# A change to a kernel

A Trainium2 kernel in Tile. Each change is traced through the code before it is run; then its result is given, and at the end why.

## The inputs

From the reference program:

~~~python
D_MODEL = 1024
BATCH = 1
SEQ = 256
DEPTH = 2
EPS = 1e-6
HEAD_DIM = 64
ATTN_PATTERNS = ((128, 1), (512, 4), (2048, 16))
N_ATTN_GROUPS = 3
HEADS_PER_GROUP = 8
N_ATTN_HEADS = N_ATTN_GROUPS * HEADS_PER_GROUP
ATTN_WIDTH = N_ATTN_HEADS * HEAD_DIM
ATTN_OUT_WIDTH = HEADS_PER_GROUP * HEAD_DIM
ROPE_THETA = 10000.0
SSD_WIDTH = 2 * D_MODEL
SSD_HEAD_DIM = 64
SSD_HEADS = SSD_WIDTH // SSD_HEAD_DIM
SSD_GROUPS = 8
SSD_HEADS_PER_GROUP = SSD_HEADS // SSD_GROUPS
SSD_STATE = 128
SSD_CHUNK = 128
SSD_CONV = 4
SSD_XBC_WIDTH = SSD_WIDTH + 2 * SSD_GROUPS * SSD_STATE
LRU_BLOCKS = 16
LRU_BLOCK_WIDTH = 80
LRU_WIDTH = LRU_BLOCKS * LRU_BLOCK_WIDTH
LRU_CONV = 4
LRU_C = 8.0
N_BRANCHES = 3
IN_SPLITS = (ATTN_WIDTH, ATTN_WIDTH, ATTN_WIDTH, SSD_WIDTH, SSD_XBC_WIDTH, SSD_HEADS,
             LRU_WIDTH, LRU_WIDTH, N_BRANCHES * D_MODEL)
IN_COLS = sum(IN_SPLITS)
MOE_GROUPS = 4
EXPERTS_PER_GROUP = 8
N_EXPERTS = MOE_GROUPS * EXPERTS_PER_GROUP
TOP_K = 2
~~~

The reference program's inputs, by name, type and shape:

~~~text
x: float32 [1, 256, 1024]
c: float32 [1, 1024]
positions: int32 [1, 256]
ada_w: float32 [2, 1024, 6144]
ada_b: float32 [2, 6144]
norm1_g: float32 [2, 1024]
norm2_g: float32 [2, 1024]
w_in: float32 [2, 1024, 16416]
ssd_conv_w: float32 [2, 4, 4096]
ssd_conv_b: float32 [2, 4096]
ssd_dt_bias: float32 [2, 32]
ssd_a_log: float32 [2, 32]
ssd_d: float32 [2, 32]
ssd_norm_g: float32 [2, 2048]
lru_conv_w: float32 [2, 4, 1280]
lru_conv_b: float32 [2, 1280]
lru_w_r: float32 [2, 16, 80, 80]
lru_b_r: float32 [2, 1280]
lru_w_i: float32 [2, 16, 80, 80]
lru_b_i: float32 [2, 1280]
lru_lambda: float32 [2, 1280]
w_br_attn: float32 [2, 512, 1024]
w_br_ssd: float32 [2, 2048, 1024]
w_br_lru: float32 [2, 1280, 1024]
w_out: float32 [2, 1024, 1024]
router_wg: float32 [2, 1024, 4]
router_bg: float32 [2, 4]
router_we: float32 [2, 1024, 4, 8]
router_be: float32 [2, 4, 8]
exp_w_gate: float32 [2, 32, 1024, 512]
exp_w_up: float32 [2, 32, 1024, 512]
exp_w_down: float32 [2, 32, 512, 1024]
final_g: float32 [1024]
~~~

## The kernel

This version passes the check below. Parts that the changes do not touch are left out, as marked.

~~~python
import math
from collections import deque
from contextlib import ExitStack, nullcontext
import numpy as np
import concourse.bass as bass
import concourse.tile as tile
from concourse import mybir
F32 = mybir.dt.float32
F32R = mybir.dt.float32r
I32 = mybir.dt.int32
AF = mybir.ActivationFunctionType
OP = mybir.AluOpType
AX = mybir.AxisListType
DEPTH = 2
EPS = 1e-6
NEG = -1e30
CAP = 64
N_PAGES, N_HALF = 42, 11
DENSE, BRANCH, OUT, MOE = (4, 8), (99, 9), (99, 4), (99, 0)
IF_AT, MOE_IF, MOE_CLAIM, MOE_LAST = 8, 6, 7, 3
LEAD, OUT_LEAD = 4, 3
Q0, K0, V0, Z0, X0, DT0, LG0, LX0, MG0 = 0, 1536, 3072, 4608, 6656, 10752, 10784, 12064, 13344
def _chunks():
    ch = []
    def put(kind, i, c0, n=512):
        ch.append((kind, i, [(c0, c0 + n)]))
    b0, c0 = X0 + 2048, X0 + 3072
    for s in range(2):
        put("B", s, b0 + 512 * s)
        put("C", s, c0 + 512 * s)
        put("X", 2 * s, X0 + 1024 * s)
        put("X", 2 * s + 1, X0 + 1024 * s + 512)
        for i in (2 * s, 2 * s + 1):
# ... lines 34 to 36 left out
    for hp in range(4):
        for kind, base in (("q", Q0), ("k", K0)):
            ch.append((kind, hp, [(base + (8 * g + 2 * hp + j) * 64 + 32 * e, base + (8 * g + 2 * hp + j) * 64 + 32 * e + 32)
                                  for e in range(2) for g in range(3) for j in range(2)]))
    for n in range(2):
        put("m", (n, 1), MG0 + 1024 + 512 * n)
    put("lx", 0, LX0)
    put("lx", 1, LX0 + 512)
    ch.append(("lxg", 0, [(LX0 + 1024, LX0 + 1280), (LG0, LG0 + 256)]))
    put("lg", 0, LG0 + 256)
    put("lg", 1, LG0 + 768)
# ... lines 48 to 51 left out
CHUNKS = _chunks()
CHUNK_W = [sum(hi - lo for lo, hi in pieces) for _, _, pieces in CHUNKS]
CHUNK_AT = [1024 * sum(CHUNK_W[:i]) for i in range(len(CHUNKS) + 1)]
def _straddles(i):
    return 0 < i < 10 and (128 * i) % 80 != 0
LRU_B = [0]
for _i in range(10):
    LRU_B.append(LRU_B[-1] + (4 if _straddles(_i) else 2))
_COLS = {}
_nc = 0
# ... lines 62 to 65 left out
NCOL = _nc
MODC = _COLS["cw"][0]
_CONST = {}
def _consts():
    i = np.arange(128)
    parts = []
    def put(name, a):
        off = sum(p.shape[1] for p in parts)
        _CONST[name] = (off, off + a.shape[1])
        parts.append(np.ascontiguousarray(a, dtype=np.float32))
    le = (i[:, None] <= i[None, :]).astype(np.float32)
    put("ident", np.eye(128))
# ... lines 78 to 88 left out
    for dil, win in ((1, 128), (4, 512), (16, 2048)):
        d = 128 + i[:, None] - np.arange(256)[None, :]
        masks.append(np.where((d >= 0) & (d <= win) & (d % dil == 0), 0.0, NEG))
    put("mask", np.concatenate(masks, axis=1))
    return np.concatenate(parts, axis=1)
CONSTS = _consts()
EARLY = _CONST["mask"][0]
def bc(ap, shape):
    return ap.to_broadcast(shape)
class Pages:
    def __init__(self, pool, n):
        self.pool, self.n, self.live, self.on_free = pool, n, 0, None
    def get(self, shape, dtype, name):
        assert self.live < self.n, name
        self.live += 1
        return self.pool.tile(shape, dtype, name=name, tag="page")
    def free(self, n=1):
        self.live -= n
        if self.on_free:
            self.on_free()
class Ring:
    def __init__(self, nc, pages, loads):
        self.nc, self.pages, self.loads = nc, pages, deque(loads)
        self.ready = deque()
        self.reserve = 0
        self.ahead = 8
        pages.on_free = self.pump
        self.on = False
    def start(self):
        self.on = True
        self.pump()
    def pump(self):
        while self.on and self.loads and len(self.ready) < self.ahead and self.pages.live < self.pages.n - self.reserve:
            self.issue()
    def issue(self):
        shape, src = self.loads.popleft()
        t = self.pages.get(shape, F32, "w")
        self.last = self.nc.sync.dma_start(t, src).ins
        self.ready.append(t)
    def take(self):
        if not self.ready:
            self.issue()
        t = self.ready.popleft()
        self.pump()
        return t
class Side:
    def __init__(self):
        self.clock, self.threads = 0, []
    def add(self, gen):
        self.threads.append([self.clock, gen])
    def tick(self, most=3):
        self.clock += 1
        n = 0
        for t in list(self.threads):
            if n >= most:
                break
            if t[0] <= self.clock:
                n += 1
                try:
                    t[0] = self.clock + next(t[1])
                except StopIteration:
                    self.threads.remove(t)
    def drain(self, keep=0):
        while len(self.threads) > keep:
            self.tick(99)
def trunk(tc, a, out):
    nc = tc.nc
    ctx = ExitStack()
    with ctx:
        cpool = ctx.enter_context(tc.tile_pool(name="const", bufs=1))
        small = ctx.enter_context(tc.tile_pool(name="small", bufs=1))
        ppool = ctx.enter_context(tc.tile_pool(name="pages", bufs=N_PAGES))
        psum = ctx.enter_context(tc.tile_pool(name="ps", bufs=1, space=bass.MemoryType.PSUM))
        Trunk(tc, nc, a, out, cpool, small, ppool, psum).run()
class Trunk:
    def __init__(self, tc, nc, a, out, cpool, small, ppool, psum):
        self.tc, self.nc, self.a, self.out = tc, nc, a, out
        self.cpool, self.small, self.psum = cpool, small, psum
        self.pages = Pages(ppool, N_PAGES)
        self.side = Side()
        self.table_op = None
    def const(self, name):
        lo, hi = _CONST[name]
        return self.cn[:, lo:hi]
    def col(self, l, name):
        lo, hi = _COLS[name]
        if lo < MODC:
            return self.modc[:, l, lo:hi]
        assert l == self.cols_of
        return self.cols[:, lo - MODC:hi - MODC]
    def k(self, shape, name, bufs=2, dtype=F32):
        return self.small.tile(shape, dtype, name=name, tag=name, bufs=bufs)
    def half(self, shape, name, dtype=F32):
        return self.small.tile(shape, dtype, name=name, tag="half", bufs=N_HALF)
    def warm(self, f, after):
        t = self.k([128, 1], "warm", 1)
        self.act(t, after, f, scale=0.0)
    def pm(self):
        t = self.psum.tile([128, 512], F32, name="pm", tag="pm", bufs=4)
        return t
    def ps(self):
        t = self.psum.tile([128, 512], F32, name="pside", tag="pside", bufs=4)
        return t
    def after(self, ins):
        return self.tc.issue_after(ins) if ins else nullcontext()
    def mm(self, o, l, r, start=True, stop=True):
        return self.nc.tensor.matmul(o, l, r, start=start, stop=stop, skip_group_check=True)
    def mm3(self, o, lh, ll, rh, rl, start, stop):
        self.mm(o, lh, rh, start, False)
        self.mm(o, lh, rl, False, False)
        self.mm(o, ll, rh, False, stop)
    def tr(self, o, i):
        self.nc.tensor.transpose(o, i, self.ident)
    def act(self, o, i, f, chain=False, **kw):
        if not chain and f in (AF.Copy, AF.Identity, AF.Square):
            self.nc.scalar.activation(out=o, in_=i, func=f, **kw)
            return
        with self.after(self.table_op):
            self.table_op = self.nc.scalar.activation(out=o, in_=i, func=f, **kw).ins
    def copy(self, o, i):
        self.nc.scalar.activation(out=o, in_=i, func=AF.Copy)
    def tt(self, o, x, y, op):
        self.nc.vector.tensor_tensor(out=o, in0=x, in1=y, op=op)
    def ts(self, o, x, s1, op0, s2=None, op1=None):
        if op1 is None:
            self.nc.vector.tensor_scalar(o, x, s1, None, op0=op0)
        else:
            self.nc.vector.tensor_scalar(o, x, s1, s2, op0=op0, op1=op1)
    def stt(self, o, x, s, y, op0, op1):
        self.nc.vector.scalar_tensor_tensor(out=o, in0=x, scalar=s, in1=y, op0=op0, op1=op1)
    def rmax(self, o, x):
        self.nc.vector.tensor_reduce(out=o, in_=x, axis=AX.X, op=OP.max)
    def rsum(self, o, x):
        self.nc.vector.tensor_reduce(out=o, in_=x, axis=AX.X, op=OP.add)
    def split_act(self, hi, lo, src):
        self.copy(hi, src)
        self.tt(lo, src, hi.bitcast(F32), OP.subtract)
    def run(self):
        nc, a = self.nc, self.a
        self.cn = self.cpool.tile([128, CONSTS.shape[1]], F32, name="cn")
        self.modc = self.cpool.tile([128, DEPTH, MODC], F32, name="modc")
        self.x = [self.pages.get([128, 1024], F32, f"x{b}") for b in range(2)]
        cT = self.cpool.tile([128, 8], F32, name="cT")
        pos = self.cpool.tile([128, 2], I32, name="pos")
        nc.scalar.dma_start(cT, a["c"])
        for b in range(2):
            nc.scalar.dma_start(self.x[b], a["x"][b * 128:(b + 1) * 128])
        nc.scalar.dma_start(self.modc, a["modc"])
        nc.scalar.dma_start(self.cn[:, 0:EARLY], a["consts"][:, 0:EARLY])
        nc.gpsimd.dma_start(pos, a["positions"])
        self.load_cols(0)
        self.ident = self.const("ident")
        self.eps = self.cpool.tile([128, 1], F32, name="eps")
        nc.vector.memset(self.eps, EPS)
        self.ler = self.cpool.tile([128, 128], F32R, name="ler")
        self.oner = self.cpool.tile([128, 1], F32R, name="oner")
        self.gtr = self.cpool.tile([128, 128], F32R, name="gtr")
        self.acol = [self.cpool.tile([128, 32], F32, name=f"acol{l}") for l in range(DEPTH)]
        ca = self.k([128, 8], "ca", 1)
        self.act(ca, cT, AF.Silu)
        self.c32 = self.cpool.tile([128, 8, 32], F32, name="c32")
        self.ca = ca
        jobs = self.jobs = [self.layer_jobs(l) for l in range(DEPTH)]
        loads = []
        for l in range(DEPTH):
            for phase in jobs[l]:
                loads += [j.loads[q] for j, q in phase if q is not None]
            loads += self.expert_loads(l)
        self.ring = Ring(nc, self.pages, loads)
        self.dense_claim()
        self.ring.reserve, self.ring.ahead = 6, 99
        self.ring.start()
        with self.after(self.ring.last):
            nc.sync.dma_start(self.cn[:, EARLY:], a["consts"][:, EARLY:])
        self.pos_in = pos
        for l in range(DEPTH):
            self.layer(l, jobs[l])
        self.final()
    def load_cols(self, l):
        self.cols = self.k([128, NCOL - MODC], "cols", 1)
        self.rows = self.k([128, 100], "rows", 1)
        self.nc.gpsimd.dma_start(self.cols, self.a["cols"][l])
        self.nc.gpsimd.dma_start(self.rows, self.a["rows"][l])
        self.cols_of = l
    def rope_tables(self, pos):
# ... lines 274 to 276 left out
        self.cos = self.cpool.tile([128, 2, 32], F32, name="cos")
        self.sin = self.cpool.tile([128, 2, 32], F32, name="sin")
        self.nsin = self.cpool.tile([128, 2, 32], F32, name="nsin")
        t = self.half([128, 2, 2, 32], "ang")
        ang, kk = t[:, 0], t[:, 1]
        for b in range(2):
# ... lines 283 to 289 left out
        for c in (c1, c2, c3):
            self.stt(ang, kk, -c, ang, OP.mult, OP.add)
        self.ts(ang, ang, math.pi - 1e-6, OP.min, -(math.pi - 1e-6), OP.max)
        self.act(self.sin, ang, AF.Sin)
        self.stt(kk, ang, -1.0, ang, OP.mult, OP.max)
        self.ts(kk, kk, -1.0, OP.mult, math.pi / 2, OP.add)
        self.act(self.cos, kk, AF.Sin)
        self.ts(self.nsin, self.sin, -1.0, OP.mult)
    def ada_job(self, l, n, kind, i):
        return Job(self, "ada", [([128, 2, 512], self.a["ada_w"][l, n, q]) for q in range(4)], (l, n, kind, i))
    def gate_page(self, l, i):
        g = self.gate[l, i] = self.pages.get([128, 1024], F32, "gate")
        src = self.a["ada_b"][l:l + 1, (2 + 3 * i) * 1024:(3 + 3 * i) * 1024]
        self.nc.gpsimd.dma_start(g, bass.AP(tensor=src.tensor, offset=src.offset, ap=[[0, 128], [1, 1024]]))
    def spread(self, p, row, start=True):
        self.mm(p, self.const("le")[0:1], row, start, True)
    def ada_finish(self, job):
        l, n, kind, i = job.arg
        co = self.half([128, 512], "cond")
        p = job.banks[0] if kind == "c" and l == self.l == 0 and i < 16 else self.ps()
        if kind == "g":
            self.copy(co, job.banks[0])
            if i % 2 == 0:
                self.gate_page(l, i // 2)
            g = self.gate[l, i // 2]
            o = g[:, (i % 2) * 512:(i % 2) * 512 + 512]
            self.mm(p, bc(self.const("sel"), [128, 128]), co)
# ... lines 317 to 328 left out
    def rstd(self, o, ss, n):
        self.act(o, ss, AF.Sqrt, scale=1.0 / n, bias=self.eps)
        self.nc.vector.reciprocal(o, o)
    def square(self, b, n, ss, junk):
        self.act(junk, self.x[b][:, 512 * n:512 * n + 512], AF.Square, accum_out=ss[:, n:n + 1])
        if n == 0:
            self.ts(ss[:, 0:1], ss[:, 0:1], 1.0 / 1024, OP.mult, EPS, OP.add)
    def rms(self, ss):
        r = self.k([128, 1], "rs", 4)
        self.act(r, ss[:, 1:2], AF.Sqrt, scale=1.0 / 1024, bias=ss[:, 0:1])
        self.nc.vector.reciprocal(r, r)
        return r
    def norm(self, b, junk):
        ss = self.k([128, 2], "ss", 4)
        for n in range(2):
            self.square(b, n, ss, junk[:, 512 * n:512 * n + 512])
        return self.rms(ss)
    def dense_claim(self):
        self.hT, self.hh, self.hl = [[self.pages.get([128, 4, 256], d, n) for h in range(2)]
                                     for n, d in (("hT", F32), ("hh", F32R), ("hl", F32R))]
    def dense_norm(self, l):
        self.dg = []
        for b in range(2):
            d = self.half([128, 128], "dg")
            self.ts(d, self.ident, self.norm(b, self.hh[b].rearrange("p k t -> p (k t)")), OP.mult)
            self.dg.append(d)
    def dense_x(self, h):
        for kp in (2 * h, 2 * h + 1):
            p = self.ps().rearrange("p (k t) -> p k t", k=2)
            for k in range(2):
                kc = 2 * kp + k
                for b in range(2):
                    self.mm(p[:, k, b * 128:(b + 1) * 128], self.x[b][:, kc * 128:(kc + 1) * 128], self.dg[b])
            self.dense_xT[kp] = p
    def dense_T(self, l, h):
        for i in range(2):
            s = slice(2 * i, 2 * i + 2)
            self.modulate(l, 0, 2 * h + i, self.dense_xT[2 * h + i])
            self.split_act(self.hh[h][:, s], self.hl[h][:, s], self.hT[h][:, s])
            self.prepare_to(2 * h + i + 1 if l else i + 1)
        self.pages.free()
    def modulate(self, l, which, kp, p):
        gs = self.acol[l][:, 16 * which:16 * which + 8]
        sh = self.acol[l][:, 16 * which + 8:16 * which + 16]
        for k in range(2):
            kc = 2 * kp + k
            o = self.hT[kc // 4][:, kc % 4]
            if k:
                self.act(o, p[:, k], AF.Identity, scale=gs[:, kc:kc + 1], bias=sh[:, kc:kc + 1])
            else:
                self.ts(o, p[:, k], gs[:, kc:kc + 1], OP.mult, sh[:, kc:kc + 1], OP.add)
    def x_T(self, kp, xn):
        p = self.ps().rearrange("p (k t) -> p k t", k=2)
        for k in range(2):
            kc = 2 * kp + k
            for b in range(2):
                self.tr(p[:, k, b * 128:(b + 1) * 128], xn[b][:, kc * 128:(kc + 1) * 128])
        return p
    def router_start(self, l):
        gs, sh = self.acol[l][:, 16:24], self.acol[l][:, 24:32]
        wr = self.k([128, 8, 36], "wr", 1)
        self.nc.gpsimd.dma_start(wr, self.a["w_router"][l])
        yield 1
        p = self.ps()
        for kc in range(8):
            self.mm(p[:, 0:36], bc(sh[:, kc:kc + 1], [128, 128]), wr[:, kc], kc == 0, kc == 7)
        self.rbias = self.k([128, 36], "rbias", 1)
        self.tt(self.rbias, p[:, 0:36], self.rows[:, 64:100], OP.add)
        self.tt(wr, wr, bc(gs[:, :, None], [128, 8, 36]), OP.mult)
        self.wr = wr
    def logits(self, n):
        if n == 0:
            self.lbank = self.pm()
        for kp in (2 * n, 2 * n + 1):
            p = self.x_T(kp, self.x)
            o = self.half([128, 2, 256], "xT")
            self.copy(o[:, 0], p[:, 0])
            self.nc.vector.tensor_copy(o[:, 1], p[:, 1])
            for k in range(2):
                kc = 2 * kp + k
                for b in range(2):
                    self.mm(self.lbank[:, b * 36:b * 36 + 36], o[:, k, b * 128:(b + 1) * 128], self.wr[:, kc], kc + b == 0, kc == 7)
    def layer_jobs(self, l):
# ... lines 412 to 436 left out
        loads = []
# ... lines 438 to 445 left out
        B, C, X = ([(j, q) for q in range(4)] for j in (main[0], main[1], main[2]))
# ... lines 447 to 459 left out
        self.ring.ahead, self.ring.reserve = DENSE
# ... lines 461 to 463 left out
    def layer(self, l, phases):
# ... lines 465 to 467 left out
        if l == 0:
            self.gate = {}
            E = mybir.EngineType
# ... lines 471 to 478 left out
        self.ring.ahead, self.ring.reserve = DENSE
# ... lines 480 to 483 left out
    def begin(self, jobs, lead=LEAD):
        self.seq, self.split_to = jobs, 0
        self.prepare_to(lead)
    def prepare_to(self, n):
        while self.split_to < min(n, len(self.seq)):
            j, q = self.seq[self.split_to]
            if q is not None:
                j.prepare(q)
            self.split_to += 1
# ... lines 493 to 530 left out
    def layer_start(self, l):
        self.xbc, self.yT, self.merged, self.rot = {}, {}, {}, {}
        self.lx, self.lg, self.vt = {}, {}, {}
        self.attn_left = 4
        self.ssd_done, self.rz = 0, None
        self.dt = None
    def dt_start(self, l, bank):
        t = self.half([128, 256], "dtT")
        self.copy(t, bank[:, 0:256])
        self.side.add(self.dt_part(l, t))
# ... lines 541 to 558 left out
        av = self.av = self.k([128, 2, 32], "av", 2)
# ... lines 560 to 569 left out
    def chunk_done(self, job):
        l, kind, i = job.arg
        B = job.banks
# ... lines 573 to 583 left out
        elif kind in ("q", "k"):
# ... lines 585 to 594 left out
        elif kind in ("lx", "lxg", "lg"):
# ... lines 596 to 622 left out
    def conv(self, o, src, w, b):
        self.act(o, src, AF.Identity, scale=w[:, 3:4], bias=b)
        for s in (1, 2, 3):
            self.stt(o[:, s:], src[:, :256 - s], w[:, 3 - s:4 - s], o[:, s:], OP.mult, OP.add)
    def rope(self, src, b):
        o = self.half([128, 6, 2, 32], "rot")
        t = self.half([128, 6, 2, 32], "rott")
        s4 = src[:, 0:384].rearrange("p (e h f) -> p e h f", e=2, h=6)
        self.tt(o.rearrange("p h e f -> p e h f"), s4, bc(self.cos[:, b][:, None, None, :], [128, 2, 6, 32]), OP.mult)
        self.tt(t[:, :, 0], s4[:, 1], bc(self.nsin[:, b][:, None, :], [128, 6, 32]), OP.mult)
        self.tt(t[:, :, 1], s4[:, 0], bc(self.sin[:, b][:, None, :], [128, 6, 32]), OP.mult)
        self.tt(o, o, t, OP.add)
        return o
    def attn_pair(self, l, hp):
        yield 1
        T = {}
# ... lines 639 to 652 left out
        sl = [slice(64 * j, 64 * j + 64) for j in range(2)]
# ... lines 654 to 674 left out
        P = [[Pa[:, j], Pb[j]] for j in range(2)]
# ... lines 676 to 685 left out
        py = self.ps()
# ... lines 687 to 707 left out
    def ssd_groups(self, l, groups):
        yield 1
        while self.dt is None:
            yield 1
        for g in groups:
            yield from self.ssd_group(l, g)
        self.pages.free(2)
    def ssd_group(self, l, g):
        Bt = self.xbc["B", g // 4][:, g % 4]
        Ct = self.xbc["C", g // 4][:, g % 4]
        X = self.xbc["X", g // 2]
# ... lines 719 to 721 left out
        R = []
# ... lines 723 to 726 left out
        L = self.pages.get([128, 2, 4, 128], F32, "L")
        D = self.pages.get([128, 1024], F32, "D")
# ... lines 729 to 749 left out
        E = D[:, 768:1024].rearrange("p (j t) -> p j t", j=2)
# ... lines 751 to 808 left out
    def third(self, u, name, dtype=F32):
        return self.pages.get([128, 4, 256], dtype, name) if u < 2 else self.half([128, 2, 256], name, dtype)
# ... lines 811 to 814 left out
        def x(i):
            return self.lx[i // 4][:, i % 4]
        def done(i):
            p = self.lp.pop(i)
            r, ig = self.lr[i // 4][:, i % 4], self.li[i // 4][:, i % 4]
            self.act(r, p[:, 0], AF.Sigmoid, bias=self.col(l, "lbr")[:, i:i + 1])
            self.act(ig, p[:, 1], AF.Sigmoid, bias=self.col(l, "lbi")[:, i:i + 1])
            self.act(self.lt[i // 4][:, i % 4], r, AF.Tanh, scale=self.k8[:, 0, i:i + 1])
            self.tt(ig, ig, x(i), OP.mult)
# ... lines 824 to 840 left out
    def lru(self, l):
# ... lines 842 to 860 left out
        for u in range(3):
# ... lines 862 to 865 left out
            hi, lo = self.third(u, "ylh", F32R), self.third(u, "yll", F32R)
            self.copy(hi, tp[u])
            yield 1
            self.tt(lo, tp[u], hi.bitcast(F32), OP.subtract)
            his.append(hi)
            los.append(lo)
            if u < 2:
                self.pages.free(4)
        self.yT[2] = (his, los)
    def wait(self, b):
        while b not in self.yT:
            self.side.tick(99)
        return self.yT[b]
    def branch_done(self, job):
        l, n, b = job.arg
        B = job.banks
        while self.rz is None:
            self.side.tick(99)
        if n not in self.merged:
            self.merged[n] = self.pages.get([128, 2, 512], F32, "mg")
        mg = self.merged[n]
        for t in range(2):
            if b == 1:
                self.stt(mg[:, t], B[t], self.rz[:, t:t + 1], self.sg[:, t], OP.mult, OP.mult)
            else:
                self.tt(self.sg[:, t], B[t], self.sg[:, t], OP.mult)
                self.tt(mg[:, t], mg[:, t], self.sg[:, t], OP.add)
        self.pages.free()
        if n == 1:
            self.pages.free(2 * min(len(self.yT[b][0]), 2 if b == 2 else 4))
        if b == 2:
            hi = self.pages.get([128, 4, 256], F32R, "mgh")
            lo = self.pages.get([128, 4, 256], F32R, "mgl")
            for u in range(2):
                p = self.ps()
                for t in range(2):
                    for bb in range(2):
                        kc = 2 * u + t
                        self.tr(p[:, t * 256 + bb * 128:t * 256 + bb * 128 + 128], mg[:, bb, kc * 128:(kc + 1) * 128])
                p3 = p.rearrange("p (t f) -> p t f", t=2)
                self.split_act(hi[:, 2 * u:2 * u + 2], lo[:, 2 * u:2 * u + 2], p3)
            self.pages.free()
            self.yT[3 + n] = ([hi], [lo])
            if n == 1:
                self.warm(AF.Sqrt, mg[:, 1, 0:1])
                self.pages.free(4)
    def out_half(self, job, n):
        g = self.gate[job.arg[0], 0]
        sl = slice(512 * n, 512 * n + 512)
        for b in range(2):
            t = self.half([128, 512], "ot")
            self.tt(t, job.banks[2 * n + b], g[:, sl], OP.mult)
            self.tt(self.x[b][:, sl], self.x[b][:, sl], t, OP.add)
        if n == 0:
            self.ss = [self.k([128, 2], "ss", 4) for b in range(2)]
        for b in range(2):
            self.square(b, n, self.ss[b], self.half([128, 512], "sq"))
        self.logits(n)
    def out_done(self, job):
        self.out_half(job, 1)
        self.pages.free(5)
    def expert_loads(self, l):
        a, out = self.a, []
        for i in range(16):
            for w, nq in (("exp_g", 4), ("exp_u", 4), ("exp_d", 4)):
                for q in range(nq):
                    for e in (2 * i, 2 * i + 1):
                        out.append(([128, 2, 512], a[w][l, e, q]))
        return out
    def route(self, l, r):
        nc = self.nc
        R = self.half([128, 8, 64], "route")
        W, self.pos, self.wo = (R[:, i].rearrange("p (b e) -> p b e", b=2) for i in range(3))
        self.W = W
        le = R[:, 3].rearrange("p (b g e) -> p b g e", b=2, g=4)
        o1, o2, lx = (R[:, i].rearrange("p (g e) -> p g e", e=8) for i in range(4, 7))
        gl = self.k([128, 2, 4], "rgl", 1)
        for o, lo, hi in ((gl, 0, 4), (le.rearrange("p b g e -> p b (g e)"), 4, 36)):
            for b in range(2):
                self.stt(o[:, b], self.lbank[:, 36 * b + lo:36 * b + hi], r[b], self.rbias[:, lo:hi], OP.mult, OP.add)
        le = le.rearrange("p b g e -> p (b g) e")
        m = self.k([128, 2, 1], "rm", 1)
        oh = self.k([128, 2, 4], "roh", 1)
        eg = self.k([128, 2, 4], "reg", 1)
        pg = self.k([128, 2, 1], "rpg", 1)
        m1 = self.k([128, 8, 1], "rm1", 1)
        m2 = self.k([128, 8, 1], "rm2", 1)
        def first_max(o, x, mx, wts, r, n):
            t = self.k([128, r, 1], f"rfm{r}", 2)
            self.rmax(mx, x)
            yield
            self.tt(o, x, bc(mx, [128, r, n]), OP.is_equal)
            yield
            self.tt(o, o, bc(wts[:, None, :], [128, r, n]), OP.mult)
            yield
            self.rmax(t, o)
            yield
            self.tt(o, o, bc(t, [128, r, n]), OP.is_equal)
            yield
        def experts():
            yield from first_max(o1, le, m1, self.const("w8"), 8, 8)
            self.stt(lx, o1, -3e38, le, OP.mult, OP.add)
            yield
            yield from first_max(o2, lx, m2, self.const("w8"), 8, 8)
        def groups():
            yield from first_max(oh, gl, m, self.const("w4"), 2, 4)
            self.tt(eg, gl, bc(m, [128, 2, 4]), OP.subtract)
            yield
            self.act(eg, eg, AF.Exp)
            yield
            self.rsum(pg, eg)
            yield
        both = [experts(), groups()]
        while both:
            for g in list(both):
                if next(g, both) is both:
                    both.remove(g)
        r4 = lambda ap: ap.rearrange("p (b g) e -> p b g e", b=2)
        A = self.k([128, 2, 4, 8], "rA", 1, F32R)
        self.tt(lx, o1, o2, OP.add)
        self.tt(A, r4(lx), bc(oh[:, :, :, None], [128, 2, 4, 8]), OP.mult)
        Af = A.rearrange("p b g e -> p (b g e)")
        p2, p3 = self.ps(), self.ps()
# ... lines 989 to 1012 left out
        def rest():
            self.stt(self.wo, self.pos, float(CAP) + 0.5, W, OP.is_gt, OP.mult)
            self.rmax(mf, p3[:, 0:32])
            nc.vector.tensor_copy(self.most, mf)
        return rest
    def moe(self, l):
        nc, ring, pages = self.nc, self.ring, self.pages
# ... lines 1020 to 1031 left out
        def gather(j):
            S = self.half([128, 2, 4, 64], "S", F32R)
# ... lines 1034 to 1036 left out
            for kp in range(4):
# ... lines 1038 to 1042 left out
                for k in range(2):
                    kc = 2 * kp + k
                    o = xe[kc // 4][:, kc % 4]
                    if k % 2:
                        self.act(o, p[:, k], AF.Identity, scale=gs[:, kc:kc + 1], bias=sh[:, kc:kc + 1])
                    else:
                        self.ts(o, p[:, k], gs[:, kc:kc + 1], OP.mult, sh[:, kc:kc + 1], OP.add)
            st[j] = [xe, S]
        def ways_back(j):
            Sf = st[j][1].bitcast(F32)
            p = self.ps()
            for i in range(2):
                for b in range(2):
                    self.tr(p[:, (2 * i + b) * 128:(2 * i + b) * 128 + 128], Sf[:, b, 2 * i:2 * i + 2].rearrange("p e s -> p (e s)"))
            ST = self.half([128, 2, 2, 128], "ST", F32R)
            nc.vector.tensor_copy(ST.rearrange("p i b t -> p (i b t)"), p)
# ... lines 1059 to 1067 left out
        def up_part(i):
# ... lines 1069 to 1071 left out
            for w in range(2):
                p = self.pm()
                for q in range(4):
                    wa, wb = ring.take(), ring.take()
                    for k in range(2):
                        kc = 2 * q + k
                        for e, wt in ((0, wa), (1, wb)):
                            self.mm(p[64 * e:64 * e + 64], xe[kc // 4][:, kc % 4, s0 + 64 * e:s0 + 64 * e + 64], wt[:, k], kc == 0, kc == 7)
                    pages.free(2)
                pb.append(p)
            av = self.half([128, 512], "ea")
            self.act(av, pb[0], AF.Silu)
            self.tt(av, av, pb[1], OP.mult)
            return av
        def turn(av):
            p = self.ps()
            for k in range(4):
                self.tr(p[:, k * 128:(k + 1) * 128], av[:, k * 128:(k + 1) * 128])
            aT = self.half([128, 4, 128], "eaT")
            self.copy(aT.rearrange("p k s -> p (k s)"), p)
            return aT
        def down_part(i, aT, last=False):
            yh, yl = ye
            ws = st[i // 2][2][:, i % 2:i % 2 + 1]
            for n in range(2):
                p = self.pm()
                for q in range(2):
                    wa, wb = ring.take(), ring.take()
                    for k in range(2):
                        kc = 2 * q + k
                        for e, wt in ((0, wa), (1, wb)):
                            self.mm(p[64 * e:64 * e + 64], aT[:, kc, 64 * e:64 * e + 64], wt[:, k], kc == 0, kc == 3)
                    pages.free(2)
                sl = slice(512 * n, 512 * n + 512)
                yt = self.half([128, 512], "yt")
                self.stt(yt, p, ws, g2[:, sl], OP.mult, OP.mult)
                self.split_act(yh[:, sl], yl[:, sl], yt)
                if last:
                    combine(i, n)
        def combine(i, n):
            ST = st[i // 2][1]
            sl = slice(512 * n, 512 * n + 512)
            for b in range(2):
                p = self.ps()
                self.mm(p, ST[:, i % 2, b], ye[0][:, sl], True, False)
                self.mm(p, ST[:, i % 2, b], ye[1][:, sl], False, True)
                self.tt(self.x[b][:, sl], self.x[b][:, sl], p, OP.add)
        xe = [pages.get([128, 4, 256], F32, "xe") for h in range(2)]
        ye = [pages.get([128, 1024], F32R, n) for n in ("yeh", "yel")]
        gather(0)
        ring.ahead, ring.reserve = MOE
        ring.pump()
        rest()
        for i in range(16):
            if i == IF_AT - 1:
                ring.reserve = MOE_IF
            if i == IF_AT:
                self.table_op = None
                self.overflow(l)
                self.table_op = None
                ring.reserve = MOE[1]
            if i == 13:
                ring.reserve = MOE_CLAIM
            av = up_part(i)
            if i == 15:
                self.warm(AF.Sqrt, av[:, 0:1])
            if i:
                for n in range(2):
                    combine(i - 1, n)
            aT = turn(av)
            if i % 2 == 0:
                ways_back(i // 2)
            elif i + 1 < 16:
                gather(i // 2 + 1)
            if i == 14 and l + 1 == DEPTH:
                self.final_gain()
            if i == 14 and l + 1 < DEPTH:
                self.dense_claim()
            if i == 14:
                ring.reserve = MOE_LAST
            if i == 2 and l + 1 < DEPTH:
                self.load_cols(l + 1)
            down_part(i, aT, i == 15)
            if i == 15 and l + 1 < DEPTH:
                self.begin(self.jobs[l + 1][-1], 2)
        pages.free(9)
    def overflow(self, l):
        nc, tc, a = self.nc, self.tc, self.a
        flag = nc.values_load(self.most[0:1, 0:1], min_val=0, max_val=256)
        with tc.If(flag > CAP):
            hT = self.hT = [self.pages.get([128, 4, 256], F32, "hT") for h in range(2)]
            ow = [self.pages.get([128, 2, 512], F32, "ow") for q in range(4)]
            for kp in range(4):
                p = self.ps().rearrange("p (k t) -> p k t", k=2)
                for k in range(2):
                    fs = slice((2 * kp + k) * 128, (2 * kp + k) * 128 + 128)
                    for b in range(2):
                        for i, part in enumerate((self.xnh, self.xnl)):
                            self.mm(p[:, k, b * 128:(b + 1) * 128], part[b][:, fs].bitcast(F32), self.ident, i == 0, i == 1)
                self.modulate(l, 1, kp, p)
            with tc.For_i(0, 32, 1) as e:
                self.table_op = None
                pw = {}
                for w in ("exp_g", "exp_u"):
                    pw[w] = [self.pm(), self.pm()]
                    for q in range(4):
                        t = ow[q]
                        nc.sync.dma_start(t, a[w][l, bass.ds(e, 1), q].rearrange("o p k n -> (o p) k n"))
                        for k in range(2):
                            kc = 2 * q + k
                            for b in range(2):
                                self.mm(pw[w][b], hT[kc // 4][:, kc % 4, b * 128:(b + 1) * 128], t[:, k], kc == 0, kc == 7)
                aT = []
                for b in range(2):
                    av = self.half([128, 512], "oa")
                    self.act(av, pw["exp_g"][b], AF.Silu)
                    self.tt(av, av, pw["exp_u"][b], OP.mult)
                    p = self.ps()
                    for k in range(4):
                        self.tr(p[:, k * 128:(k + 1) * 128], av[:, k * 128:(k + 1) * 128])
                    t = self.half([128, 4, 128], "oaT")
                    self.copy(t.rearrange("p k s -> p (k s)"), p)
                    aT.append(t)
                for n in range(2):
                    pd = [self.pm(), self.pm()]
                    for q in range(2):
                        t = ow[2 * n + q]
                        nc.sync.dma_start(t, a["exp_d"][l, bass.ds(e, 1), 2 * n + q].rearrange("o p k n -> (o p) k n"))
                        for k in range(2):
                            kc = 2 * q + k
                            for b in range(2):
                                self.mm(pd[b], aT[b][:, kc], t[:, k], kc == 0, kc == 3)
                    sl = slice(512 * n, 512 * n + 512)
                    for b in range(2):
                        t = self.half([128, 512], "oy")
                        self.tt(t, pd[b], self.gate[l, 1][:, sl], OP.mult)
                        self.stt(self.x[b][:, sl], t, self.wo[:, b, bass.ds(e, 1)], self.x[b][:, sl], OP.mult, OP.add)
            self.pages.free(6)
    def final_gain(self):
        fg = self.fg = self.pages.get([128, 1024], F32, "fg")
        self.nc.gpsimd.dma_start(fg[0:1], self.a["final_g"])
        for n in range(2):
            p, sl = self.ps(), slice(512 * n, 512 * n + 512)
            self.spread(p, fg[0:1, sl])
            self.copy(fg[:, sl], p)
    def final(self):
        nc, fg = self.nc, self.fg
        for b in range(2):
            o = self.pages.get([128, 1024], F32, "o")
            r = self.norm(b, o)
            for n in range(2):
                sl = slice(512 * n, 512 * n + 512)
                self.stt(o[:, sl], self.x[b][:, sl], r, fg[:, sl], OP.mult, OP.mult)
                nc.sync.dma_start(self.out[b * 128:(b + 1) * 128, sl], o[:, sl])
class Job:
    def __init__(self, T, kind, loads, arg, width=512):
        self.T, self.kind, self.loads, self.arg, self.width = T, kind, loads, arg, width
        self.hl = {}
    def prepare(self, q):
        T = self.T
        w = T.ring.take()
        if self.kind in ("ada", "lru", "dt"):
            self.hl[q] = w
            return
        shape = self.loads[q][0]
        hi = T.pages.get(shape, F32R, "wh")
        lo = T.pages.get(shape, F32R, "wl")
        T.copy(hi, w)
        eng = T.nc.gpsimd if q % 2 and self.kind == "feat" and self.arg[1] in ("B", "C", "X") else T.nc.vector
        eng.tensor_tensor(out=lo, in0=w, in1=hi.bitcast(F32), op=OP.subtract)
        T.pages.free()
        self.hl[q] = (hi, lo)
    def product(self, q):
        T, nq = self.T, len(self.loads)
        if self.kind == "lru":
            T.lru_gates(self.arg[0], q, self.hl.pop(q))
            T.pages.free()
            return
        if self.kind == "ada":
            if q == 0:
                self.banks = [T.ps() if self.arg[0] == T.l == 0 and self.arg[2] == "c" and self.arg[3] < 16 else T.pm()]
            p, w = self.banks[0], self.hl[q]
            for k in range(2):
                kc = 2 * q + k
                r, j = divmod(kc, 4)
                T.mm(p[32 * j:32 * j + 32], T.c32[:, kc], w[:, k], r == 0, r == 1)
            T.pages.free()
            return
        if self.kind == "dt":
            p, w = T.ps(), self.hl.pop(q)
            for kc in range(8):
                r, j = divmod(kc, 4)
                for i, h in enumerate((T.hh, T.hl)):
                    T.mm(p[32 * j:32 * j + 32, 0:256], w[:, kc], h[kc // 4][:, kc % 4].bitcast(F32), r + i == 0, r + i == 2)
            T.pages.free()
            T.dt_start(self.arg[0], p)
            return
        hi, lo = self.hl.pop(q)
        if self.kind == "feat":
            if q == 0:
                self.banks = [T.ps(), T.ps()] if self.arg == (0, "X", 0) else [T.pm(), T.pm()]
            for t in range(4):
                o = self.banks[t // 2][:, (t % 2) * 256:(t % 2) * 256 + 256]
# ... lines 1275 to 1294 left out
        else:
            if q == 0:
                self.banks = [T.pm(), T.pm()]
            for b in range(2):
                bs = slice(b * 128, b * 128 + 128)
                for k in range(2):
# ... lines 1301 to 1305 left out
                    T.mm3(self.banks[b][:, 0:self.width], yh[kc // 4][:, kc % 4, bs], yl[kc // 4][:, kc % 4, bs], hi[:, k], lo[:, k],
                          kc == 0, kc == 2 * nq - 1)
        T.pages.free(2)
    def finish(self):
        T = self.T
        if self.kind in ("lru", "dt"):
            return
        {"ada": T.ada_finish, "tok": T.chunk_done, "feat": T.chunk_done, "branch": T.branch_done,
         "out": T.out_done}[self.kind](self)
def _tiles(w, rows, n):
    lead = w.shape[:-2]
    k = len(lead)
    w = w.reshape(lead + (rows // 256, 2, 128, n, 512))
    return np.ascontiguousarray(w.transpose(tuple(range(k)) + (k + 3, k, k + 2, k + 1, k + 4)))
def lay_out(inp):
    L = DEPTH
    f = {k: np.asarray(v) for k, v in inp.items()}
    def cols(v):
        return v.reshape(L, -1, 128).transpose(0, 2, 1)
    cw = f["ssd_conv_w"].reshape(L, 4, 32, 128).transpose(0, 3, 2, 1).reshape(L, 128, 128)
    lcw = f["lru_conv_w"].reshape(L, 4, 10, 128).transpose(0, 3, 2, 1).reshape(L, 128, 40)
    dsk = np.repeat(f["ssd_d"], 64, axis=1)
    ab = f["ada_b"].reshape(L, 6, 1024)
    mod = [cols(f["norm1_g"]), cols(f["norm2_g"]), cols(ab[:, 1]), cols(ab[:, 0]), cols(ab[:, 4]), cols(ab[:, 3])]
    packed = [cw, cols(f["ssd_conv_b"]), cols(f["ssd_norm_g"]), lcw, cols(f["lru_conv_b"]), cols(f["lru_b_r"]),
              cols(f["lru_b_i"]), cols(f["lru_lambda"]), cols(dsk)]
    row = np.concatenate([f["ssd_dt_bias"], f["ssd_a_log"], f["router_bg"], f["router_be"].reshape(L, 32)], axis=1)
    w_in = f["w_in"]
    chunks = []
    for (_, _, pieces), w in zip(CHUNKS, CHUNK_W):
        c = np.concatenate([w_in[:, :, lo:hi] for lo, hi in pieces], axis=2)
        chunks.append(c.reshape(L, 4, 2, 128, w).transpose(0, 1, 3, 2, 4).reshape(L, 1024 * w))
    w_dt = w_in[:, :, DT0:DT0 + 32].reshape(L, 8, 128, 32)
    full = np.zeros((L, 2, 1280, 1280), np.float32)
    for g, name in enumerate(("lru_w_r", "lru_w_i")):
# ... lines 1341 to 1343 left out
    for i in range(10):
        at, before = slice(128 * i, 128 * i + 128), slice(128 * i - 128, 128 * i)
        for g in range(2):
            blocks.append(full[:, g, at, at])
            if _straddles(i):
                blocks.append(np.concatenate([full[:, g, before, 128 * i:128 * i + 64], full[:, g, at, 128 * i - 64:128 * i]], axis=2))
    br = np.concatenate([f["w_br_ssd"], f["w_br_attn"], f["w_br_lru"]], axis=1)
    router = np.concatenate([f["router_wg"], f["router_we"].reshape(L, 1024, 32)], axis=2)
    arrays = {
        "x": f["x"].reshape(256, 1024),
        "c": f["c"].reshape(8, 128).T,
        "positions": f["positions"].reshape(2, 128).T,
        "consts": CONSTS,
        "modc": np.concatenate(mod, axis=2).transpose(1, 0, 2),
        "cols": np.concatenate(packed, axis=2),
        "rows": np.broadcast_to(row[:, None, :], (L, 128, 100)),
        "ada_b": f["ada_b"],
        "ada_w": _tiles(f["ada_w"], 1024, 12),
        "w_in": np.concatenate(chunks, axis=1),
        "w_dt": w_dt.transpose(0, 2, 1, 3),
        "lru_w": np.stack(blocks, axis=2),
        "w_br": _tiles(br, 3840, 2),
        "w_out": _tiles(f["w_out"], 1024, 2),
        "w_router": router.reshape(L, 8, 128, 36).transpose(0, 2, 1, 3),
        "exp_g": _tiles(f["exp_w_gate"], 1024, 1)[:, :, 0],
        "exp_u": _tiles(f["exp_w_up"], 1024, 1)[:, :, 0],
        "exp_d": _tiles(f["exp_w_down"], 512, 2).reshape(L, 32, 4, 128, 2, 512),
        "final_g": f["final_g"].reshape(1, 1024),
    }
    return {k: np.ascontiguousarray(v) for k, v in arrays.items()}
def kernel(**inputs):
    import concourse.bacc as _bacc
    from concourse.bass_utils import run_bass_kernel_spmd as _run
    nc = _bacc.Bacc("TRN2", target_bir_lowering=False, num_devices=1)
    arrays, args = {}, {}
    for name, arr in lay_out(inputs).items():
        arrays[f"in_{name}_dram"] = arr
        args[name] = nc.dram_tensor(f"in_{name}_dram", arr.shape, mybir.dt.from_np(arr.dtype), kind="ExternalInput").ap()
    out = nc.dram_tensor("out_0_dram", (256, 1024), F32, kind="ExternalOutput").ap()
    with tile.TileContext(nc) as tc:
        trunk(tc, args, out)
    r = _run(nc, [arrays], core_ids=[0])
    return r.results[0]["out_0_dram"].reshape(1, 256, 1024)
~~~

## The check

Each version is built for the chip and then run in the instruction-level simulator with its race detector on. The run must end, and the outputs must be finite and agree with the reference within bounds. A version can fail by a data race, a semaphore race, a deadlock, NaN or inf, wrong values, a read of memory that it has not written, or a refusal by the build. The simulator fills memory that was never written with NaN and refuses most reads of bytes that still belong to an earlier tile. Tile gives a tile its slot at its first write; tiles of one tag take their slots in the order in which the code first writes them, while other ready work may be reordered; a deadlock over slots is found when the kernel is built.

## Change 1, to the kernel above

~~~diff
--- before.py
+++ after.py
@@ -15,7 +15,7 @@
 EPS = 1e-6
 NEG = -1e30
 CAP = 64
-N_PAGES, N_HALF = 42, 11
+N_PAGES, N_DOUBLE, N_HALF = 36, 3, 11
 DENSE, BRANCH, OUT, MOE = (4, 8), (99, 9), (99, 4), (99, 0)
 IF_AT, MOE_IF, MOE_CLAIM, MOE_LAST = 8, 6, 7, 3
 LEAD, OUT_LEAD = 4, 3
@@ -106,9 +106,12 @@
         self.live -= n
         if self.on_free:
             self.on_free()
+class Doubles:
+    def __init__(self, pool, n):
+        self.pool, self.n, self.live = pool, n, 0
 class Ring:
-    def __init__(self, nc, pages, loads):
-        self.nc, self.pages, self.loads = nc, pages, deque(loads)
+    def __init__(self, nc, pages, doubles, loads):
+        self.nc, self.pages, self.doubles, self.loads = nc, pages, doubles, deque(loads)
         self.ready = deque()
         self.reserve = 0
         self.ahead = 8
@@ -118,11 +121,21 @@
         self.on = True
         self.pump()
     def pump(self):
-        while self.on and self.loads and len(self.ready) < self.ahead and self.pages.live < self.pages.n - self.reserve:
+        while self.on and self.loads and len(self.ready) < self.ahead:
+            if len(self.loads[0][0]) == 4:
+                if self.doubles.live == self.doubles.n:
+                    break
+            elif self.pages.live >= self.pages.n - self.reserve:
+                break
             self.issue()
     def issue(self):
         shape, src = self.loads.popleft()
-        t = self.pages.get(shape, F32, "w")
+        if len(shape) == 4:
+            assert self.doubles.live < self.doubles.n
+            self.doubles.live += 1
+            t = self.doubles.pool.tile(shape, F32, name="wd", tag="double")
+        else:
+            t = self.pages.get(shape, F32, "w")
         self.last = self.nc.sync.dma_start(t, src).ins
         self.ready.append(t)
     def take(self):
@@ -158,13 +171,15 @@
         cpool = ctx.enter_context(tc.tile_pool(name="const", bufs=1))
         small = ctx.enter_context(tc.tile_pool(name="small", bufs=1))
         ppool = ctx.enter_context(tc.tile_pool(name="pages", bufs=N_PAGES))
+        dpool = ctx.enter_context(tc.tile_pool(name="doubles", bufs=N_DOUBLE))
         psum = ctx.enter_context(tc.tile_pool(name="ps", bufs=1, space=bass.MemoryType.PSUM))
-        Trunk(tc, nc, a, out, cpool, small, ppool, psum).run()
+        Trunk(tc, nc, a, out, cpool, small, ppool, dpool, psum).run()
 class Trunk:
-    def __init__(self, tc, nc, a, out, cpool, small, ppool, psum):
+    def __init__(self, tc, nc, a, out, cpool, small, ppool, dpool, psum):
         self.tc, self.nc, self.a, self.out = tc, nc, a, out
         self.cpool, self.small, self.psum = cpool, small, psum
         self.pages = Pages(ppool, N_PAGES)
+        self.doubles = Doubles(dpool, N_DOUBLE)
         self.side = Side()
         self.table_op = None
     def const(self, name):
@@ -254,7 +269,7 @@
             for phase in jobs[l]:
                 loads += [j.loads[q] for j, q in phase if q is not None]
             loads += self.expert_loads(l)
-        self.ring = Ring(nc, self.pages, loads)
+        self.ring = Ring(nc, self.pages, self.doubles, loads)
         self.dense_claim()
         self.ring.reserve, self.ring.ahead = 6, 99
         self.ring.start()
@@ -927,10 +942,12 @@
     def expert_loads(self, l):
         a, out = self.a, []
         for i in range(16):
-            for w, nq in (("exp_g", 4), ("exp_u", 4), ("exp_d", 4)):
-                for q in range(nq):
+            for w in ("exp_g", "exp_u"):
+                for q in range(4):
                     for e in (2 * i, 2 * i + 1):
                         out.append(([128, 2, 512], a[w][l, e, q]))
+            for q in range(4):
+                out.append(([128, 2, 2, 512], a["exp_d"][l, i, q]))
         return out
     def route(self, l, r):
         nc = self.nc
@@ -1096,12 +1113,13 @@
             for n in range(2):
                 p = self.pm()
                 for q in range(2):
-                    wa, wb = ring.take(), ring.take()
+                    wd = ring.take()
                     for k in range(2):
                         kc = 2 * q + k
-                        for e, wt in ((0, wa), (1, wb)):
-                            self.mm(p[64 * e:64 * e + 64], aT[:, kc, 64 * e:64 * e + 64], wt[:, k], kc == 0, kc == 3)
-                    pages.free(2)
+                        for e in range(2):
+                            self.mm(p[64 * e:64 * e + 64], aT[:, kc, 64 * e:64 * e + 64], wd[:, e, k], kc == 0, kc == 3)
+                    self.doubles.live -= 1
+                    ring.pump()
                 sl = slice(512 * n, 512 * n + 512)
                 yt = self.half([128, 512], "yt")
                 self.stt(yt, p, ws, g2[:, sl], OP.mult, OP.mult)
@@ -1161,6 +1179,7 @@
         with tc.If(flag > CAP):
             hT = self.hT = [self.pages.get([128, 4, 256], F32, "hT") for h in range(2)]
             ow = [self.pages.get([128, 2, 512], F32, "ow") for q in range(4)]
+            oh = [[self.half(s, n) for b in range(2)] for s, n in (([128, 512], "oa"), ([128, 4, 128], "oaT"), ([128, 512], "oy"))]
             for kp in range(4):
                 p = self.ps().rearrange("p (k t) -> p k t", k=2)
                 for k in range(2):
@@ -1169,44 +1188,49 @@
                         for i, part in enumerate((self.xnh, self.xnl)):
                             self.mm(p[:, k, b * 128:(b + 1) * 128], part[b][:, fs].bitcast(F32), self.ident, i == 0, i == 1)
                 self.modulate(l, 1, kp, p)
-            with tc.For_i(0, 32, 1) as e:
-                self.table_op = None
-                pw = {}
-                for w in ("exp_g", "exp_u"):
-                    pw[w] = [self.pm(), self.pm()]
-                    for q in range(4):
-                        t = ow[q]
-                        nc.sync.dma_start(t, a[w][l, bass.ds(e, 1), q].rearrange("o p k n -> (o p) k n"))
-                        for k in range(2):
-                            kc = 2 * q + k
-                            for b in range(2):
-                                self.mm(pw[w][b], hT[kc // 4][:, kc % 4, b * 128:(b + 1) * 128], t[:, k], kc == 0, kc == 7)
-                aT = []
-                for b in range(2):
-                    av = self.half([128, 512], "oa")
-                    self.act(av, pw["exp_g"][b], AF.Silu)
-                    self.tt(av, av, pw["exp_u"][b], OP.mult)
-                    p = self.ps()
-                    for k in range(4):
-                        self.tr(p[:, k * 128:(k + 1) * 128], av[:, k * 128:(k + 1) * 128])
-                    t = self.half([128, 4, 128], "oaT")
-                    self.copy(t.rearrange("p k s -> p (k s)"), p)
-                    aT.append(t)
-                for n in range(2):
-                    pd = [self.pm(), self.pm()]
-                    for q in range(2):
-                        t = ow[2 * n + q]
-                        nc.sync.dma_start(t, a["exp_d"][l, bass.ds(e, 1), 2 * n + q].rearrange("o p k n -> (o p) k n"))
-                        for k in range(2):
-                            kc = 2 * q + k
-                            for b in range(2):
-                                self.mm(pd[b], aT[b][:, kc], t[:, k], kc == 0, kc == 3)
-                    sl = slice(512 * n, 512 * n + 512)
+            for par in range(2):
+                with tc.For_i(0, 16, 1) as ep:
+                    self.overflow_expert(l, hT, ow, oh, ep, par)
+            self.pages.free(6)
+    def overflow_expert(self, l, hT, ow, oh, ep, par):
+        nc, a = self.nc, self.a
+        e = ep * 2 + par
+        self.table_op = None
+        pw = {}
+        for w in ("exp_g", "exp_u"):
+            pw[w] = [self.pm(), self.pm()]
+            for q in range(4):
+                t = ow[q]
+                nc.sync.dma_start(t, a[w][l, bass.ds(e, 1), q].rearrange("o p k n -> (o p) k n"))
+                for k in range(2):
+                    kc = 2 * q + k
                     for b in range(2):
-                        t = self.half([128, 512], "oy")
-                        self.tt(t, pd[b], self.gate[l, 1][:, sl], OP.mult)
-                        self.stt(self.x[b][:, sl], t, self.wo[:, b, bass.ds(e, 1)], self.x[b][:, sl], OP.mult, OP.add)
-            self.pages.free(6)
+                        self.mm(pw[w][b], hT[kc // 4][:, kc % 4, b * 128:(b + 1) * 128], t[:, k], kc == 0, kc == 7)
+        aT = []
+        for b in range(2):
+            av = oh[0][b]
+            self.act(av, pw["exp_g"][b], AF.Silu)
+            self.tt(av, av, pw["exp_u"][b], OP.mult)
+            p = self.ps()
+            for k in range(4):
+                self.tr(p[:, k * 128:(k + 1) * 128], av[:, k * 128:(k + 1) * 128])
+            t = oh[1][b]
+            self.copy(t.rearrange("p k s -> p (k s)"), p)
+            aT.append(t)
+        for n in range(2):
+            pd = [self.pm(), self.pm()]
+            for q in range(2):
+                t = ow[2 * n + q]
+                nc.sync.dma_start(t, a["exp_d"][l, bass.ds(ep, 1), 2 * n + q][:, :, par].rearrange("o p k n -> (o p) k n"))
+                for k in range(2):
+                    kc = 2 * q + k
+                    for b in range(2):
+                        self.mm(pd[b], aT[b][:, kc], t[:, k], kc == 0, kc == 3)
+            sl = slice(512 * n, 512 * n + 512)
+            for b in range(2):
+                t = oh[2][b]
+                self.tt(t, pd[b], self.gate[l, 1][:, sl], OP.mult)
+                self.stt(self.x[b][:, sl], t, self.wo[:, b, bass.ds(e, 1)], self.x[b][:, sl], OP.mult, OP.add)
     def final_gain(self):
         fg = self.fg = self.pages.get([128, 1024], F32, "fg")
         self.nc.gpsimd.dma_start(fg[0:1], self.a["final_g"])
@@ -1367,7 +1391,7 @@
         "w_router": router.reshape(L, 8, 128, 36).transpose(0, 2, 1, 3),
         "exp_g": _tiles(f["exp_w_gate"], 1024, 1)[:, :, 0],
         "exp_u": _tiles(f["exp_w_up"], 1024, 1)[:, :, 0],
-        "exp_d": _tiles(f["exp_w_down"], 512, 2).reshape(L, 32, 4, 128, 2, 512),
+        "exp_d": _tiles(f["exp_w_down"], 512, 2).reshape(L, 16, 2, 4, 128, 2, 512).transpose(0, 1, 3, 4, 2, 5, 6),
         "final_g": f["final_g"].reshape(1, 1024),
     }
     return {k: np.ascontiguousarray(v) for k, v in arrays.items()}
~~~

### Trace

1. Hunks in order.
- Constants: `N_PAGES` goes from 42 to 36; new `N_DOUBLE` = 3.
- `Doubles`: a live counter. `Ring` takes it, and `pump`/`issue` send loads with a 4-dim shape to tag "double".
- `trunk`/`Trunk`: new SBUF pool `dpool`, bufs=3.
- `expert_loads`: `exp_d` becomes 4 loads of [128,2,2,512] per pair.
- `down_part`: one `ring.take()`, `wd[:, e, k]`, `doubles.live -= 1`.
- `overflow`: six "half" tiles `oh` made before the loops; two `For_i(0,16)` loops; `e = ep * 2 + par`.
- `lay_out`: `exp_d` becomes [L,16,4,128,2,2,512].

2. SBUF space. A page is 1024 × 4 = 4096 B per partition. Before: 42 × 4096 = 172032 B. After: 36 × 4096 + 3 × 8192 = 147456 + 24576 = 172032 B. The total is unchanged.

3. Layout. The old array was [L,32,4,128,2,512]. The reshape splits expert 32 into (i=16, e=2): dims (L,i,e,q,p,k,n). `transpose(0,1,3,4,2,5,6)` gives (L,i,q,p,e,k,n). `a["exp_d"][l, i, q]` is [128,e,k,512], matching the tile. `wd[:, e, k]` is expert 2i+e, row block k, the old `wt[:, k]`. Takes run n=0 q=0, n=0 q=1, n=1 q=0, n=1 q=1, which equals load index 2n+q. In the overflow, `[l, ds(ep,1), 2n+q]` is [1,128,2,2,512], and `[:, :, par]` selects the e axis, giving expert 2·ep+par = `e`. The indices agree.

4. Do dense loads with 4-dim shapes fall into the doubles branch? `ada_job` loads are [128,2,512]. The other load shapes are built in `layer_jobs`, which is left out. From `lay_out`, `w_dt[l]` is [128,8,32] and `lru_w[l]` is [128,blocks,128], both 3-dim. The printed lines show no such case.

5. Double counter. Pair i has 16 page loads, then doubles d0..d3. During `up_part(i)` the pump issues d0,d1,d2 (live=3) and breaks at d3. `down_part`: take d0 (the pump inside `take` breaks), matmuls, live=2, `ring.pump()` issues d3 into d0's slot after d0's readers are traced, then the next pair's pages. Take d1: live 2; d2: live 1; d3: live 0, less whatever the pump issued for pair i+1. `take` calls `issue` only with `ready` empty, and then no double is held, so `assert self.doubles.live < self.doubles.n` holds. The last pair ends with live=0.

6. `oh` and the half slots. All six are written before they are read: `act(av, ...)`, `copy(t.rearrange(...), p)`, `tt(t, pd[b], ...)`. `oh[2][b]` is rewritten at n=1 after its n=0 reader, a dependency Tile tracks on the tile. The old body used 2+2+4 = 8 half tiles; six now stay live across both loops, next to `R` and the gathered `S`, within `N_HALF` = 11 on the printed lines. PSUM use per body is unchanged: four `pm` banks, with `pw["exp_g"]` released before `pd`.

7. Does the page budget cover the claims that bypass the ring? `Pages.get` has `assert self.live < self.n`. The reserves are relative to n, so ring prefetch shrinks with n, while fixed holdings do not. The dense phases keep `DENSE, BRANCH, OUT` with six fewer pages and cannot use doubles. Printed holders in the dense phase include `x` 2, `hT` 2 until `dense_T` frees them, `hh`/`hl` 4, gates 2, `xbc` chunks, `yT` hi/lo (SSD 8), `L`/`D`, `merged`, `mgh`/`mgl`, and the prepared hi/lo pairs, two pages each. `prepare` forces `take` and two `get`s regardless of the reserve. The peak depends on `layer`, `chunk_done`, `ssd_group` and `lru`, which are left out, so no total can be formed here.

8. MoE reserve around the overflow. Fixed holders: `x` 2, `xe` 2, `ye` 2, and by `pages.free(9)` five more (`xnh`/`xnl` 4, gate 1): 11 with `x`. With `MOE` = (99,0), the ring may fill to 36. The prefetch is now also cut by the doubles: the queue is FIFO and the pump breaks at a double when three are live.
- In `down_part(i)`, after d0 is consumed, d3 is issued, then up to 16 pages of pair i+1: live = 11 + 16 = 27.
- After d1 is consumed, d0' is issued; then d1', then d2'; the pump stops at d3'.
So in MoE, before `dense_claim`, at most 16 ring pages are ahead, and live ≤ 27 without the overflow's own pages.

9. The question raised by removing `pages.free(2)` from `down_part`: in the old code those frees drained live pages towards n − reserve before a claim. At i=7 `reserve = MOE_IF` = 6, limit 30. After `down_part(7)` live = 27. `overflow` gets 2 + 4 = 6: 33 ≤ 36, and the assert holds. `free(6)` inside the `If` calls `pump`; the head is d3' with doubles.live = 3, so no ring load is traced inside the `If`. The old code had the reserve block that; here the doubles count does.

10. End of layer 0. i=13 sets reserve 7, limit 29. At i=14, after `up_part(14)` all 16 pages are freed and the pump is stopped at d3: live = 11. `dense_claim` takes 6: 17. Reserve becomes 3, limit 33. `down_part(14)` issues 16 pages: 33. `up_part(15)` frees them: 17. In `down_part(15)`, after d3 is issued, the pump continues with layer 1 dense loads up to `len(ready) < 99` and live < 33: 33. `begin(..., 2)`: `prepare` takes, gets 2 (35), frees 1 (34); the second gets 2 (35, then 36, with the assert seeing 34 and 35), frees 1. The assert holds exactly. Old code: same reserve 3 against 42, same margin. For layer 1, `final_gain` takes one page from 11, and `final` two.

11. Slot order. Each tag's slots are given at first write, and the counter never exceeds the pool size. The double loads share the sync queue with page loads, but each is traced only after the readers of a freed slot, so no load waits on a later-traced reader. The `wd` matmul operand is fp32 SBUF, as `wt` was. The overflow uses `ds(e,1)` with `e = ep*2+par`, a register expression, on DRAM and on `self.wo`; the range is 0..31. The Trainium skill does not say whether the builder restricts this.

12. Weighing. Layout, doubles count, the overflow claim and the layer hand-over all close on printed lines. The open risk is the dense-phase peak at 36 pages tripping `assert self.live < self.n`, which would be a build refusal; its deciding lines are left out, and the reserves of 8 and 9 pages are counted from n. The riskiest new access is `wd[:, e, k]` from a reused double slot; `self.doubles.live -= 1` comes after the matmuls and before `ring.pump()`, so the next load is traced behind that slot's readers, and Tile adds the wait. The forecast is a pass, with refusal by the build as the main alternative.

Verdict before the run: it passes the check (chance of passing: 57 in 100).

### Result

The version passed the check.

## Why change 1 passed

A near version deadlocked:

~~~text
DeadlockException: Deadlock detected!
Tile oa_7806 (needed by I-7699, BassTileConditionalBlock from kernel.py::1179) is waiting for a slot of tag 'half' of pool 'small' (bufs=11); only 3 of that tag's slots are held (by ST_7433, S_7572, route_6314), but this control-flow block can't start until as many are free as its body uses.
Tile wd_8045 (needed by I-8046, InstDMACopy from kernel.py::139) is waiting for a slot of tag 'double' of pool 'doubles' (bufs=2); all of that tag's slots are held by wd_7673, wd_7679.
If the tiles on a line above must be live at the same time, raise bufs= for their tag or give some of them another tag.
  line 1406, in kernel: with tile.TileContext(nc) as tc:
~~~

From that version to this one (the hunks that bear on the fault; one other is left out):

~~~diff
--- before.py
+++ after.py
@@ -1180,4 +1180,5 @@
             hT = self.hT = [self.pages.get([128, 4, 256], F32, "hT") for h in range(2)]
             ow = [self.pages.get([128, 2, 512], F32, "ow") for q in range(4)]
+            oh = [[self.half(s, n) for b in range(2)] for s, n in (([128, 512], "oa"), ([128, 4, 128], "oaT"), ([128, 512], "oy"))]
             for kp in range(4):
                 p = self.ps().rearrange("p (k t) -> p k t", k=2)
@@ -1188,9 +1189,9 @@
                             self.mm(p[:, k, b * 128:(b + 1) * 128], part[b][:, fs].bitcast(F32), self.ident, i == 0, i == 1)
                 self.modulate(l, 1, kp, p)
-            with tc.For_i(0, 16, 1) as ep:
-                for par in range(2):
-                    self.overflow_expert(l, hT, ow, ep, par)
+            for par in range(2):
+                with tc.For_i(0, 16, 1) as ep:
+                    self.overflow_expert(l, hT, ow, oh, ep, par)
             self.pages.free(6)
-    def overflow_expert(self, l, hT, ow, ep, par):
+    def overflow_expert(self, l, hT, ow, oh, ep, par):
         nc, a = self.nc, self.a
         e = ep * 2 + par
@@ -1208,5 +1209,5 @@
         aT = []
         for b in range(2):
-            av = self.half([128, 512], "oa")
+            av = oh[0][b]
             self.act(av, pw["exp_g"][b], AF.Silu)
             self.tt(av, av, pw["exp_u"][b], OP.mult)
@@ -1214,5 +1215,5 @@
             for k in range(4):
                 self.tr(p[:, k * 128:(k + 1) * 128], av[:, k * 128:(k + 1) * 128])
-            t = self.half([128, 4, 128], "oaT")
+            t = oh[1][b]
             self.copy(t.rearrange("p k s -> p (k s)"), p)
             aT.append(t)
@@ -1228,5 +1229,5 @@
             sl = slice(512 * n, 512 * n + 512)
             for b in range(2):
-                t = self.half([128, 512], "oy")
+                t = oh[2][b]
                 self.tt(t, pd[b], self.gate[l, 1][:, sl], OP.mult)
                 self.stt(self.x[b][:, sl], t, self.wo[:, b, bass.ds(e, 1)], self.x[b][:, sl], OP.mult, OP.add)
~~~

The fragile place is the "half" tag at `tc.If(flag > CAP)`. The deciding rule comes from the message, not from a skill page: a control-flow block cannot start until as many slots of a tag are free as its body uses beyond those that its own tiles already hold.

The tag has 11 slots. The message shows three held at the block (`ST_7433`, `S_7572`, `route_6314`), so 8 are free. `R` is read inside the block through `self.wo`, and `ST` by `combine(i - 1, n)` after it.

One expert body called `self.half` for "oa" 2 times, "oaT" 2 times and "oy" 4 times: 8 tiles. The starting kernel traced that body once, which likely filled the 8 free slots exactly. The near version traced it twice through `for par in range(2)`: 16 tiles, enough to use all 11 slots, against 8 free, and `oa_7806` waited for ever.

This version also traces the body twice, but `oh = [[self.half(s, n) for b in range(2)] ...` makes 6 tiles once, and `oh[0][b]`, `oh[1][b]`, `oh[2][b]` reuse them: 3 + 6 = 9 of 11. Each is written before it is read.

The `wd_8045` wait is likely a consequence, since its holders' readers are traced after the stuck block. The message gives `bufs=2` for that tag where this version has `N_DOUBLE` = 3, so the versions differ there too, outside the hunks shown; that does not change the count of "half". The loop swap without `oh` is not run. The pass says nothing about the chip.

The trace in hindsight. Step 6 decided it: 6 tiles against the old 8, within 11. It lacked the block-entry rule and omitted `ST`, so holders total 3 + 6 = 9. Step 12 ranked `wd[:, e, k]` riskiest instead of this count.

Step 5 is false in "During `up_part(i)` the pump issues d0,d1,d2": by step 8's own count, for i ≥ 1 they are issued in `down_part(i - 1)`. Its "live 0, less whatever the pump issued for pair i+1" has the wrong sign: those loads add to the count.

Steps 4 and 7 rested on left-out lines; steps 8 to 10 on a guessed 11 fixed pages, so step 12 is false in saying that the overflow claim and the layer hand-over "close on printed lines".

The pass settles the 36-page doubt of step 7 and the build of `ep * 2 + par` in step 11. No run shows that the overflow branch executed.

To carry over. When a change traces a body more times inside a `tc.If`, count the tiles of each tag that the block uses, up to `bufs`, and compare that with `bufs` minus the tiles held across the block that it does not use; tiles made once and reused count once. A count above `bufs` alone need not fail: this version's block traces 16 "pm" tiles with `bufs=4` and passes, likely because none of that tag is held across it.
